# Turning the modulation rows into per-partition columns on the tensor engine (`turn_rows`, used by the start-up and by `mod_chunk`)

A Trainium2 kernel in raw Bass, reviewed for correctness before it was run.

## The reference

~~~python
import jax
import jax.numpy as jnp
from jax import lax
import numpy as np
D_MODEL = 1024
BATCH = 1
SEQ = 128
DEPTH = 2
DEC_BATCH = 1
DEC_SEQ = 512
PAST_LEN = 128
GRID_W = 64
EPS = 1e-6
ADA_CHUNKS = 6
GLA_W = D_MODEL // 4
GLA_DK = 64
GLA_DV = 64
GLA_HEADS = GLA_W // GLA_DV
GLA_RANK = 16
GLA_NORMALIZER = 16.0
GLA_CHUNK = 64
CONV_W = D_MODEL // 4
CONV_GROUPS = 4
CONV_K = 31
HEAD_DIM = 64
ATT_W = D_MODEL // 2
ATT_HEADS = ATT_W // HEAD_DIM
ATT_KV_HEADS = 2
ATT_GROUP = ATT_HEADS // ATT_KV_HEADS
Q_BLOCK = 128
ROPE_THETA = 10000.0
MIX_W = GLA_W + CONV_W + ATT_W
IN_SIZES = (GLA_HEADS * GLA_DK, GLA_HEADS * GLA_DK, GLA_W, GLA_W, GLA_RANK, GLA_RANK,
            CONV_W, CONV_W, ATT_W, ATT_KV_HEADS * HEAD_DIM, ATT_KV_HEADS * HEAD_DIM)
IN_COLS = sum(IN_SIZES)
PEER_HEADS = 8
PEER_NKEYS = 128
PEER_EXPERTS = PEER_NKEYS * PEER_NKEYS
PEER_DKEY = 128
PEER_TOPK = 16
TOKEN_BLOCK = 128
kernel_name = 'hymba_gla_conformer_gqa_peer_diffusion_step'
def rms_norm(x, g):
    xf = x.astype(jnp.float32)
    y = xf * lax.rsqrt(jnp.mean(xf * xf, axis=-1, keepdims=True) + EPS)
    return (y * g.astype(jnp.float32)).astype(x.dtype)
def group_layer_norm(u, g, b):
    bsz, t, ch = u.shape
    uf = u.astype(jnp.float32).reshape(bsz, t, CONV_GROUPS, ch // CONV_GROUPS)
    d = uf - jnp.mean(uf, axis=-1, keepdims=True)
    y = (d * lax.rsqrt(jnp.mean(d * d, axis=-1, keepdims=True) + EPS)).reshape(bsz, t, ch)
    return (y * g.astype(jnp.float32) + b.astype(jnp.float32)).astype(u.dtype)
def rope_axis(x, pos):
    m = x.shape[-1] // 2
    freqs = ROPE_THETA ** (-jnp.arange(m, dtype=jnp.float32) / m)
    ang = pos.astype(jnp.float32)[:, None] * freqs[None, :]
    cos = jnp.cos(ang)[None, :, None, :]
    sin = jnp.sin(ang)[None, :, None, :]
    xf = x.astype(jnp.float32)
    x1, x2 = xf[..., :m], xf[..., m:]
    return jnp.concatenate([x1 * cos - x2 * sin, x1 * sin + x2 * cos], axis=-1).astype(x.dtype)
def rope_2d(x):
    t = x.shape[1]
    rows = t // GRID_W
    pos = jnp.arange(rows * GRID_W)
    half = x.shape[-1] // 2
    return jnp.concatenate([rope_axis(x[..., :half], pos // GRID_W),
                            rope_axis(x[..., half:], pos % GRID_W)], axis=-1)
def attend(q, k, v):
    bsz, t = q.shape[:2]
    nb = t // Q_BLOCK
    qb = q.reshape(bsz, nb, Q_BLOCK, ATT_KV_HEADS, ATT_GROUP, HEAD_DIM).transpose(1, 0, 2, 3, 4, 5)
    def block(qi):
        s = jnp.einsum('bqkgd,bskd->bkgqs', qi, k).astype(jnp.float32)
        p = jax.nn.softmax(s, axis=-1).astype(v.dtype)
        return jnp.einsum('bkgqs,bskd->bqkgd', p, v)
    o = lax.map(block, qb)
    return o.transpose(1, 0, 2, 3, 4, 5).reshape(bsz, t, ATT_W)
def gla_chunk_scan(q, k, v, log_a, s0):
    bsz, t, nh, _ = q.shape
    n = t // GLA_CHUNK
    def chunks(z):
        return z.astype(jnp.float32).reshape(bsz, n, GLA_CHUNK, nh, z.shape[-1]).transpose(1, 0, 3, 2, 4)
    qc, kc, vc = chunks(q), chunks(k), chunks(v)
    bc = jnp.cumsum(chunks(log_a), axis=-2)
    lower = jnp.tril(jnp.ones((GLA_CHUNK, GLA_CHUNK), dtype=bool))
    def step(state, inp):
        qi, ki, vi, bi = inp
        q_dec = qi * jnp.exp(bi)
        k_dec = ki * jnp.exp(-bi)
        a = jnp.where(lower, jnp.einsum('bhid,bhjd->bhij', q_dec, k_dec), 0.0)
        o = jnp.einsum('bhij,bhje->bhie', a, vi) + jnp.einsum('bhid,bhde->bhie', q_dec, state)
        b_last = bi[:, :, -1, :]
        state = state * jnp.exp(b_last)[..., None] + jnp.einsum(
            'bhjd,bhje->bhde', ki * jnp.exp(b_last[:, :, None, :] - bi), vi)
        return state, o
    state, o = lax.scan(step, s0.astype(jnp.float32), (qc, kc, vc, bc))
    o = o.transpose(1, 0, 3, 2, 4).reshape(bsz, t, nh, v.shape[-1])
    return o.astype(q.dtype), state
def dwconv(u, w, b):
    ch = u.shape[-1]
    y = lax.conv_general_dilated(u, w[:, None, :].astype(u.dtype), (1,), [(CONV_K // 2, CONV_K // 2)],
                                 dimension_numbers=('NWC', 'WIO', 'NWC'), feature_group_count=ch)
    return y + b
def peer(h, wq, sub_keys, peer_u, peer_v):
    bsz, t, d = h.shape
    flat = h.reshape(-1, TOKEN_BLOCK, d)
    def block(xb):
        n = xb.shape[0]
        qry = (xb @ wq).reshape(n, PEER_HEADS, 2, PEER_DKEY // 2)
        s1 = jnp.einsum('nhd,hkd->nhk', qry[:, :, 0], sub_keys[:, 0]).astype(jnp.float32)
        s2 = jnp.einsum('nhd,hkd->nhk', qry[:, :, 1], sub_keys[:, 1]).astype(jnp.float32)
        v1, i1 = lax.top_k(s1, PEER_TOPK)
        v2, i2 = lax.top_k(s2, PEER_TOPK)
        cand = (v1[..., :, None] + v2[..., None, :]).reshape(n, PEER_HEADS, PEER_TOPK * PEER_TOPK)
        cidx = (i1[..., :, None] * PEER_NKEYS + i2[..., None, :]).reshape(n, PEER_HEADS, PEER_TOPK * PEER_TOPK)
        sc, pos = lax.top_k(cand, PEER_TOPK)
        idx = jnp.take_along_axis(cidx, pos, axis=-1)
        g = jax.nn.softmax(sc, axis=-1)
        act = jax.nn.gelu(jnp.einsum('nd,nhkd->nhk', xb, peer_u[idx]).astype(jnp.float32), approximate=False)
        w = (g * act).astype(xb.dtype)
        return jnp.einsum('nhk,nhkd->nd', w, peer_v[idx])
    return lax.map(block, flat).reshape(bsz, t, d)
def trunk_layer(x, cvec, p, l, ctx):
    bsz, t, _ = x.shape
    m = jax.nn.silu(cvec) @ p['ada_w'][l] + p['ada_b'][l]
    m = m.reshape(m.shape[:-1] + (1, ADA_CHUNKS, D_MODEL))
    shift1, scale1, gate1, shift2, scale2, gate2 = [m[..., i, :] for i in range(ADA_CHUNKS)]
    h = rms_norm(x, p['norm1_g'][l]) * (1 + scale1) + shift1
    proj = h @ p['w_in'][l]
    gq, gk, gv, gg, gaf, gab, cval, cgate, aq, ak, av = jnp.split(
        proj, np.cumsum(IN_SIZES)[:-1].tolist(), axis=-1)
    def heads(z, dh):
        return z.reshape(bsz, t, -1, dh)
    la_f = jax.nn.log_sigmoid((gaf @ p['gla_a_w_f'][l] + p['gla_a_b_f'][l]).astype(jnp.float32)) / GLA_NORMALIZER
    la_b = jax.nn.log_sigmoid((gab @ p['gla_a_w_b'][l] + p['gla_a_b_b'][l]).astype(jnp.float32)) / GLA_NORMALIZER
    qg = heads(gq, GLA_DK) * (GLA_DK ** -0.5)
    kg = heads(gk, GLA_DK)
    vg = heads(gv, GLA_DV)
    if ctx is None:
        s0_f = jnp.zeros((bsz, GLA_HEADS, GLA_DK, GLA_DV), jnp.float32)
        s0_b = s0_f
    else:
        s0_f, s0_b = ctx[2], ctx[3]
    o_f, s_f = gla_chunk_scan(qg, kg, vg, heads(la_f, GLA_DK), s0_f)
    o_b, s_b = gla_chunk_scan(jnp.flip(qg, 1), jnp.flip(kg, 1), jnp.flip(vg, 1),
                              jnp.flip(heads(la_b, GLA_DK), 1), s0_b)
    o_gla = rms_norm(o_f + jnp.flip(o_b, 1), p['gla_norm_g'][l]) * jax.nn.silu(heads(gg, GLA_DV))
    o_gla = o_gla.reshape(bsz, t, GLA_W)
    u = cval * jax.nn.sigmoid(cgate)
    u = dwconv(u, p['conv_w'][l], p['conv_b'][l])
    u = jax.nn.silu(group_layer_norm(u, p['conv_norm_g'][l], p['conv_norm_b'][l]))
    qa = rms_norm(heads(aq, HEAD_DIM), p['q_norm_g'][l])
    ka = rms_norm(heads(ak, HEAD_DIM), p['k_norm_g'][l])
    va = heads(av, HEAD_DIM)
    if ctx is None:
        keys, vals = ka, va
    else:
        qa = rope_2d(qa)
        keys = jnp.concatenate([ctx[0], rope_2d(ka)], axis=1)
        vals = jnp.concatenate([ctx[1], va], axis=1)
    qa = (qa * (HEAD_DIM ** -0.5)).reshape(bsz, t, ATT_KV_HEADS, ATT_GROUP, HEAD_DIM)
    o_att = attend(qa, keys, vals)
    mix = jnp.concatenate([o_gla, u, o_att], axis=-1) @ p['w_out'][l]
    x = x + gate1 * mix
    h2 = rms_norm(x, p['norm2_g'][l]) * (1 + scale2) + shift2
    x = x + gate2 * peer(h2, p['peer_wq'][l], p['peer_keys'][l], p['peer_u'][l], p['peer_v'][l])
    return x, ka, va, s_f.astype(x.dtype), s_b.astype(x.dtype)
def setup_inputs(seed: int = 0) -> dict:
    key = jax.random.key(seed)
    ks = jax.random.split(key, 32)
    def nrm(k, shape, s):
        return jax.random.normal(k, shape, jnp.float32) * s
    def gain(k, shape):
        return 1.0 + 0.02 * jax.random.normal(k, shape, jnp.float32)
    return {
        'x_prompt': nrm(ks[0], (BATCH, SEQ, D_MODEL), 1.0),
        'x_sample': nrm(ks[1], (DEC_BATCH, DEC_SEQ, D_MODEL), 1.0),
        'c': nrm(ks[2], (DEC_BATCH, D_MODEL), 1.0),
        'cache_k': nrm(ks[3], (DEC_BATCH, DEPTH, PAST_LEN, ATT_KV_HEADS, HEAD_DIM), 1.0),
        'cache_v': nrm(ks[4], (DEC_BATCH, DEPTH, PAST_LEN, ATT_KV_HEADS, HEAD_DIM), 1.0),
        'state_gla': nrm(ks[5], (DEC_BATCH, DEPTH, 2, GLA_HEADS, GLA_DK, GLA_DV), 1.0),
        'c_ctx': nrm(ks[6], (D_MODEL,), 1.0),
        'ada_w': nrm(ks[7], (DEPTH, D_MODEL, ADA_CHUNKS * D_MODEL), 0.5 * D_MODEL ** -0.5),
        'ada_b': nrm(ks[8], (DEPTH, ADA_CHUNKS * D_MODEL), 0.02),
        'norm1_g': gain(ks[9], (DEPTH, D_MODEL)),
        'norm2_g': gain(ks[10], (DEPTH, D_MODEL)),
        'w_in': nrm(ks[11], (DEPTH, D_MODEL, IN_COLS), D_MODEL ** -0.5),
        'gla_a_w_f': nrm(ks[12], (DEPTH, GLA_RANK, GLA_HEADS * GLA_DK), GLA_RANK ** -0.5),
        'gla_a_b_f': nrm(ks[13], (DEPTH, GLA_HEADS * GLA_DK), 0.02),
        'gla_a_w_b': nrm(ks[14], (DEPTH, GLA_RANK, GLA_HEADS * GLA_DK), GLA_RANK ** -0.5),
        'gla_a_b_b': nrm(ks[15], (DEPTH, GLA_HEADS * GLA_DK), 0.02),
        'gla_norm_g': gain(ks[16], (DEPTH, GLA_HEADS, GLA_DV)),
        'conv_w': nrm(ks[17], (DEPTH, CONV_K, CONV_W), CONV_K ** -0.5),
        'conv_b': nrm(ks[18], (DEPTH, CONV_W), 0.02),
        'conv_norm_g': gain(ks[19], (DEPTH, CONV_W)),
        'conv_norm_b': nrm(ks[20], (DEPTH, CONV_W), 0.02),
        'q_norm_g': gain(ks[21], (DEPTH, HEAD_DIM)),
        'k_norm_g': gain(ks[22], (DEPTH, HEAD_DIM)),
        'w_out': nrm(ks[23], (DEPTH, MIX_W, D_MODEL), MIX_W ** -0.5),
        'peer_wq': nrm(ks[24], (DEPTH, D_MODEL, PEER_HEADS * PEER_DKEY), D_MODEL ** -0.5),
        'peer_keys': nrm(ks[25], (DEPTH, PEER_HEADS, 2, PEER_NKEYS, PEER_DKEY // 2), (PEER_DKEY // 2) ** -0.5),
        'peer_u': nrm(ks[26], (DEPTH, PEER_EXPERTS, D_MODEL), D_MODEL ** -0.5),
        'peer_v': nrm(ks[27], (DEPTH, PEER_EXPERTS, D_MODEL), 0.5),
    }
def reference(x_prompt, x_sample, c, cache_k, cache_v, state_gla, c_ctx, ada_w, ada_b, norm1_g, norm2_g,
              w_in, gla_a_w_f, gla_a_b_f, gla_a_w_b, gla_a_b_b, gla_norm_g, conv_w, conv_b,
              conv_norm_g, conv_norm_b, q_norm_g, k_norm_g, w_out, peer_wq, peer_keys, peer_u, peer_v):
    p = {'ada_w': ada_w, 'ada_b': ada_b, 'norm1_g': norm1_g, 'norm2_g': norm2_g, 'w_in': w_in,
         'gla_a_w_f': gla_a_w_f, 'gla_a_b_f': gla_a_b_f, 'gla_a_w_b': gla_a_w_b, 'gla_a_b_b': gla_a_b_b,
         'gla_norm_g': gla_norm_g, 'conv_w': conv_w, 'conv_b': conv_b, 'conv_norm_g': conv_norm_g,
         'conv_norm_b': conv_norm_b, 'q_norm_g': q_norm_g, 'k_norm_g': k_norm_g, 'w_out': w_out,
         'peer_wq': peer_wq, 'peer_keys': peer_keys, 'peer_u': peer_u, 'peer_v': peer_v}
    x = x_prompt
    ks_, vs_, sts_ = [], [], []
    for l in range(DEPTH):
        x, k_l, v_l, sf_l, sb_l = trunk_layer(x, c_ctx, p, l, None)
        ks_.append(k_l)
        vs_.append(v_l)
        sts_.append(jnp.stack([sf_l, sb_l], axis=1))
    y_prompt = x
    new_cache_k = jnp.stack(ks_, axis=1)
    new_cache_v = jnp.stack(vs_, axis=1)
    new_state_gla = jnp.stack(sts_, axis=1)
    x = x_sample
    for l in range(DEPTH):
        ctx = (cache_k[:, l], cache_v[:, l], state_gla[:, l, 0], state_gla[:, l, 1])
        x, _, _, _, _ = trunk_layer(x, c, p, l, ctx)
    y_sample = x
    return (y_prompt, y_sample, new_cache_k, new_cache_v, new_state_gla)
_drawn_inputs = setup_inputs
def setup_inputs(seed=0):
    import zlib
    import numpy as np
    out = dict(_drawn_inputs(seed))
    spreads = {}
    factors = {'cache_k': 4.191,
     'cache_v': 3.635,
     'state_gla': 7.217,
     'norm2_g': 3.152,
     'gla_a_b_f': 8.0,
     'gla_a_b_b': 7.613,
     'gla_norm_g': 7.266,
     'conv_b': 5.72,
     'conv_norm_g': 7.351,
     'conv_norm_b': 7.608,
     'q_norm_g': 8.0,
     'k_norm_g': 3.31}
    for name, (base, spread) in spreads.items():
        noise = np.random.default_rng([zlib.crc32(name.encode()), seed]).standard_normal(out[name].shape)
        drawn = base * np.exp(spread * noise) if base else spread * noise
        out[name] = jnp.asarray(drawn.astype(out[name].dtype))
    for name, factor in factors.items():
        out[name] = (out[name] * factor).astype(out[name].dtype)
    return out
~~~

## The kernel before

This version failed with a data race:

~~~text
PsumBankConflict: PSUM bank conflict (core 0): PE WRITE(ps) and the earlier PE WRITE(ps) both use PSUM bank 4, partitions 0-31, and nothing orders them: the earlier instruction is PE instruction #161 and engine PE is only synchronized with PE instructions through #52. PSUM collision: two Tensor Engine matmuls from different row tiles (stationary operands at SBUF partitions 0 and 32, tiling mode 32x128) write the same PSUM bank quadrant (partitions 0-127 and 0-127) without ordering. The PE array runs different row tiles of one tiling mode concurrently; on trn2 this is NRT error 1004 (PSUM_COLLISION) at 4 or more fp32 columns per matmul and silently wrong sums at 1-2 columns. Order the two with a semaphore wait, or put them on different banks. (neuron-cc's scheduler fences such pairs, in a pass concourse does not run; Tile serializes the accesses to each PSUM bank.)
Prior Instruction I-11254 :  PE Matmult wait:S[m_row_done]>=1 out=[dt.float32@ps_set+2304:[[4096, 128], [1, 2]]] in=[dt.float32@constants_set:[[2642, 2], [1, 2]], dt.float32@arena_set+33800:[[37680, 2], [1, 128]]] start_tensor_calc=True stop_tensor_calc=True tile_size=(32, 128) tile_position=(0, 0) 
Current Instruction I-11255 :  PE Matmult out=[dt.float32@ps_set+2306:[[4096, 128], [1, 2]]] in=[dt.float32@constants_set+84576:[[2642, 2], [1, 2]], dt.float32@arena_set+1239560:[[37680, 2], [1, 128]]] start_tensor_calc=True stop_tensor_calc=True tile_size=(32, 128) tile_position=(32, 0) 
~~~

Parts that the change does not touch are left out, as marked.

~~~python
import numpy as np
import concourse.bass as bass
from concourse import mybir
from contextlib import ExitStack
F32 = mybir.dt.float32
U32 = mybir.dt.uint32
BF16 = mybir.dt.bfloat16
ALU = mybir.AluOpType
ACT = mybir.ActivationFunctionType
AX = mybir.AxisListType
P = 128
D = 1024
KT = D // P
DEPTH = 2
N_SAMPLE, N_PROMPT = 512, 128
NTOK = N_SAMPLE + N_PROMPT
NT = NTOK // P
NT_S = N_SAMPLE // P
CHUNK = 64
NCH = NTOK // CHUNK
TAPS = 31
PAD = TAPS // 2
EPS = 1e-6
NCOLS = 2336
GQ0, GK0, GV0, GG0, GA0, CV0, CG0, AQ0, AK0, AV0 = 0, 256, 512, 768, 1024, 1056, 1312, 1568, 2080, 2208
HEADS, TOPK, NKEYS = 8, 16, 128
EXPERTS = NKEYS * NKEYS
WRING = 3
RING = 8
DIAGS = 4
LIVE = 4
T = 40
C_ID, C_MEAN, C_ROT, C_DUP, C_MASK, C_COS, C_SIN, C_SCAN, C_IOTA, C_ONE, C_EYE2 = (
    0, 128, 256, 384, 640, 896, 1408, 1920, 2560, 2576, 2578)
C_END = 2642
HALF = P // 2
R_CB, R_CNG, R_CNB, R_GLG, R_ABF, R_ABB, R_QG, R_KG, R_END = 62, 64, 66, 68, 70, 72, 74, 75, 76
def group_of(t):
    return 0 if t < NT_S else 1
def build(nc, x_prompt, x_sample, c, cache_k, cache_v, state_gla, c_ctx, ada_w, ada_b, norm1_g, norm2_g,
# ... lines 41 to 44 left out
    with ctx:
        def sb(name, shape, dt=F32):
            return ctx.enter_context(nc.sbuf_tensor(name, shape, dt))
        def sem(name):
            return ctx.enter_context(nc.semaphore(name))
        CST = sb("constants", [P, C_END])
        X = sb("residual", [P, NT, D])
        MOD2 = sb("peer_modulation", [P, 3, 2, D])
        ident = CST[:, C_ID:C_ID + P]
        mean_mat = CST[:, C_MEAN:C_MEAN + P]
        rot_mat = CST[:, C_ROT:C_ROT + P]
        masks = CST[:, C_MASK:C_MASK + 256].rearrange("p (a b) -> p a b", a=2)
        cos_t = CST[:, C_COS:C_COS + N_SAMPLE]
        sin_t = CST[:, C_SIN:C_SIN + N_SAMPLE]
        scan_keep = CST[:, C_SCAN:C_SCAN + NTOK]
        iota16 = CST[:, C_IOTA:C_IOTA + 16]
        eye2 = CST[:, C_EYE2:C_EYE2 + HALF]
        cond = sb("cond", [P, 2, KT])
        cond_s = sb("cond_silu", [P, KT, 32])
# ... lines 64 to 93 left out
        A = sb("arena", [P, 37680])
# ... lines 95 to 104 left out
        HT = at3(6144, KT, NTOK)
# ... lines 106 to 108 left out
        SQ = at(19456, NTOK)
        SD = at(20096, NTOK)
        RT = at(20736, N_SAMPLE)
        CK = at(21248, P)
        KC = at(21376, P)
        CV = at3(21504, 2, NTOK)
        CG = at3(22784, 2, NTOK)
        AQ = at3(24064, 4, NTOK)
        AK = at(26624, NTOK)
        GA = A[0:32, 27264:27904]
        GK = at3(27904, 2, NTOK)
        GQ = at3(29184, 2, NTOK)
        GG = at3(30464, 2, NTOK)
        UPW = N_SAMPLE + N_PROMPT + 4 * PAD
        UP = at3(31744, 2, UPW)
        VT = at3(33144, NT, 384)
        vec_rows = A[0:R_END, 24064:24192]
        CX = at3(11264, 2, NTOK)
        CVAL = at(12544, P)
        KOUT = at(12672, P)
        MIX = at3(6144, KT, NTOK)
        KTD = at3(16512, 2, 768)
        PR = at3(18432, 2, NTOK)
        PRT = at3(19712, 2, NTOK)
        OTOK = at(20992, 512)
        LZ = at3(21504, 4, NTOK)
        ST = A[:, 12544:18176].rearrange("p (i s e) -> p i s e", i=4, s=11)
        LA = at3(0, 4, NTOK)
        KK = at3(20736, 4, NTOK)
        QD = at3(18176, 4, NTOK)
        KD = at3(23296, 4, NTOK)
        KKT = A[:, 35064:37624].rearrange("p (i t f) -> p i t f", i=4, t=NT)
        ATM = A[:, 31744:32768].rearrange("p (r h d i) -> p r h d i", r=2, h=2, d=2)
        OG = at3(20736, 2, NTOK)
        OSQ = at3(22016, 2, NTOK)
        OSD = at3(25856, 2, NTOK)
        CSQ = at3(25856, 2, NTOK)
        WOUT = [at3(0, 4, D), at3(12288, 4, D)]
        TMP = at(34168, D)
        gain2 = at(35192, D)
        xsq = at(11264, D)
        UR = at3(0, RING, D)
        VR = at3(8192, RING, D)
        WQ = at3(16384, KT, D)
        H2 = at3(26624, 2, D)
        H2T = at3(28672, KT, P)
        KRAW = at3(32000, HEADS, P)
        QT = at(29824, P)
        SCC = at3(29952, 2, NKEYS)
        SC2 = at3(30208, 2, NKEYS)
        CAND = at(30464, 256)
        CAND2 = at(30720, 256)
        OH = at(30976, 512)
        DG = at3(31488, DIAGS, HALF)
        KEYS = at3(24576, HEADS, 256)
        PS = ctx.enter_context(nc.psum_tensor("ps", [P, 8, 512], F32))
        PSF = PS[:, :, :].rearrange("p b n -> p (b n)")
# ... lines 166 to 169 left out
        S = {n: sem(n) for n in (
# ... lines 171 to 204 left out
        PH = 3
# ... lines 206 to 208 left out
        BLOCKS = ([(CG[:, 0, :], P, CG0), (CV[:, 0, :], P, CV0), (CG[:, 1, :], P, CG0 + P), (CV[:, 1, :], P, CV0 + P)]
# ... lines 210 to 214 left out
        NB = len(BLOCKS)
        WIDE = 4
        CHUNKS = [(0, 512 * n) for n in range(WIDE, 12)] + [(1, 512 * n) for n in range(12)]
        NC = len(CHUNKS)
        COLS = range(8, 8 + WIDE)
        FIRST_MOD = 3
# ... lines 221 to 224 left out
        IN_PROJECT = NB - FIRST_MOD
# ... lines 226 to 228 left out
        scratch = nc.dram_tensor("modulation_rows", (DEPTH, 2, 6 * D), F32, kind="Internal").ap()
        UNITS = [(AK, R_KG)] + [(AQ[:, j, :], R_QG) for j in range(4)]
        NU = len(UNITS)
        STEPS = [(t, h) for t in range(NT) for h in range(8)]
        NS = len(STEPS)
# ... lines 234 to 248 left out
        UPD = updates()
        NUPD = len(UPD)
        EARLY_TAPS = 18
        VBANK = (4, 5, 6)
        SEGS = ((0, N_SAMPLE, 0), (N_SAMPLE, N_PROMPT, N_SAMPLE + 2 * PAD))
        N_OUT = 10
        GROUPS = range(2)
        block = ctx.enter_context(nc.Block())
        @block.sync
        def _(sp):
# ... lines 259 to 296 left out
            def start():
# ... lines 298 to 300 left out
                sp.dma_start(X[:, NT_S, :], x_prompt[0]).then_inc(S["x_in"], 16)
                sp.dma_start(CST[:, :], consts).then_inc(S["const_in"], 16)
                aw = ada_w[0].rearrange("(p k) n -> p k n", p=P)
                for n in range(WIDE):
                    sp.dma_start(wide_slab[n], aw[:, :, 512 * n:512 * n + 512]).then_inc(wide_in[n], 16)
                    if n == 0:
                        sp.dma_start(ada_bias, ada_b[0:1, 0:2 * D]).then_inc(S["adab_in"], 16)
                for l in range(DEPTH):
                    sp.dma_start(gain_col[:, l, :], norm1_g[l].rearrange("(k p) -> p k", p=P),
                                 allow_slow_non_contiguous=True).then_inc(S["gain1_in"], 16)
                for b in range(WRING):
                    load_block(0, b)
                sp.wait_ge(S["m_ps"], WIDE)
                load_vectors(0)
            def project(l):
                if l:
                    sp.wait_ge(S["phase"], 4 * PH * l)
                wi = w_in[l].rearrange("(k p) n -> p k n", p=P)
                sp.dma_start(w_v[:, :, 0:256], wi[:, :, GV0:GV0 + 256]).then_inc(S["wv_in"], 16)
                sp.dma_start(w_v[:, :, 256:384], wi[:, :, AV0:AV0 + P]).then_inc(S["wv_in"], 16)
                for b in range(NB):
                    if b + WRING < NB:
                        sp.wait_ge(S["proj_ps"], NB * l + b + 1)
                        load_block(l, b + WRING)
                    if b == 0:
                        sp.wait_ge(S["ht_ps"], NT * l + NT)
                        sp.dma_start(CVAL, cache_v[0, l].rearrange("s h d -> s (h d)")).then_inc(S["misc_in"], 16)
                        sp.wait_ge(S["zeros_ready"], 1)
                        for dr, w in enumerate((gla_a_w_f, gla_a_w_b)):
                            sp.dma_start(gla_w[16 * dr:16 * dr + 16, dr, :], w[l]).then_inc(S["misc_in"], 16)
                    if l == 0 and b == 1:
                        load_chunk(0)
                    if l == 0 and in_project(b) is not None:
                        chunk_done(in_project(b))
                sp.wait_ge(S["kout_ready"], l + 1)
                sp.dma_start(new_k[0, l].rearrange("s h d -> s (h d)"), KOUT).then_inc(S["out_done"], 16)
                sp.wait_ge(S["vt_ready"], NT * (l + 1))
                sp.dma_start(new_v[0, l].rearrange("s h d -> s (h d)"), VT[:, NT_S, 256:384])\
                    .then_inc(S["out_done"], 16)
                if l == 0:
                    for n in range(IN_PROJECT, NC):
                        chunk_done(n)
                    sp.wait_ge(S["mod_out"], 64 * stored(NC))
                load_rows(l, GATE1.unsqueeze(1), 2, 1, "gate_in")
                load_rows(l, MOD2[:, :, :, :], 3, 3, "mod2_in")
            def gla(l):
                sp.wait_ge(S["st_zero"], l + 1)
                for i in range(4):
                    for hb in range(2):
                        q = slice(64 * hb, 64 * hb + 64)
                        sp.dma_start(ST[q, i, 0 if i < 2 else 7, q],
                                     state_gla[0, l, i // 2, 2 * (i % 2) + hb]).then_inc(S["st_in"], 16)
                sp.wait_ge(S["st_ready"], NUPD * (l + 1))
                for i in range(4):
                    for hb in range(2):
                        q = slice(64 * hb, 64 * hb + 64)
                        sp.dma_start(new_state[0, l, i // 2, 2 * (i % 2) + hb],
                                     ST[q, i, 10, q]).then_inc(S["out_done"], 16)
            def out_project(l):
                sp.wait_ge(S["og_ps"], 2 * NT * (l + 1))
                wo = w_out[l].rearrange("(k p) n -> p k n", p=P)
                sp.dma_start(WOUT[0], wo[:, 0:4, :]).then_inc(wout_in[0], 16)
                sp.dma_start(gain2, norm2_g[l:l + 1, :].to_broadcast([P, D])).then_inc(S["gain2_in"], 16)
                for s in range(2):
                    sp.dma_start(KRAW[:, :, 64 * s:64 * s + 64],
                                 peer_keys[l, :, s].rearrange("h k d -> k h d")).then_inc(S["keys_in"], 16)
                sp.wait_ge(S["out_done"], 16 * N_OUT * (l + 1))
                sp.wait_ge(S["phase"], 4 * (PH * l + 2))
                sp.dma_start(WOUT[1], wo[:, 4:8, :]).then_inc(wout_in[1], 16)
                sp.dma_start(WQ, peer_wq[l].rearrange("(k p) n -> p k n", p=P)).then_inc(S["wq_in"], 16)
            def peer(l):
                if l + 1 == DEPTH:
                    return
                sp.wait_ge(S["q_ps"], HEADS * NT * (l + 1))
                for b in range(WRING):
                    load_block(l + 1, b)
                load_vectors(l + 1)
            start()
            for l in range(DEPTH):
                for stage in (project, gla, out_project, peer):
                    stage(l)
            for t in range(NT):
                sp.wait_ge(S["y_ready"], NT * (DEPTH - 1) + t + 1)
                dst = y_sample[0, P * t:P * t + P, :] if t < NT_S else y_prompt[0]
                sp.dma_start(dst, X[:, t, :]).then_inc(S["out_done"], 16)
            sp.wait_ge(S["out_done"], 16 * (N_OUT * DEPTH + NT))
        @block.gpsimd
        def _(pool):
            u_rows = peer_u.rearrange("l e d -> (l e) d")
            v_rows = peer_v.rearrange("l e d -> (l e) d")
            pool.memset(cond_s[:, :, :], 0.0).then_inc(S["cond_zero"], 1)
            pool.memset(gla_w[:, :, :], 0.0).then_inc(S["zeros_ready"], 1)
            for l in range(DEPTH):
                if l == 0:
                    pool.wait_ge(S["m_row_done"], WIDE)
                pool.memset(UP[:, :, :], 0.0)
                pool.wait_ge(S["vec_ready"], l + 1)
                pool.wait_ge(S["ht_ps"], NT * l + NT)
                pool.drain().then_inc(S["pad_ready"], 1)
                pool.wait_ge(S["proj_ev"], NB * l + 2)
                for o, n, q in SEGS:
                    pool.tensor_tensor(UP[:, 0, q + PAD:q + PAD + n], CV[:, 0, o:o + n], CG[:, 0, o:o + n], ALU.mult)
                for j in range(TAPS):
                    pool.drain()
                    w = vec[:, j:j + 1]
                    for o, n, q in SEGS:
                        src = UP[:, 0, q + j:q + j + n]
                        if j == 0:
                            pool.tensor_scalar(CX[:, 0, o:o + n], src, w, vec[:, R_CB:R_CB + 1], ALU.mult, ALU.add)
                        else:
                            pool.tensor_scalar(CV[:, 0, o:o + n], src, w, None, ALU.mult)
                    if j:
                        pool.drain()
                        pool.tensor_tensor(CX[:, 0, :], CX[:, 0, :], CV[:, 0, :], ALU.add)
                pool.drain().then_inc(S["conv_done"], 1)
                phase_end(pool, PH * l + 1)
                pool.wait_ge(S["out_done"], 16 * (N_OUT * l + 2))
                pool.memset(ST[:, :, :, :], 0.0).then_inc(S["st_zero"], 1)
                phase_end(pool, PH * l + 2)
                pool.memset(KEYS[:, :, :], 0.0).then_inc(S["keys_zero"], 1)
                pool.wait_ge(S["mix_ps"], NT * (l + 1))
                pool.wait_ge(S["res_done"], NT * (l + 1))
                pool.wait_ge(S["ss2_done"], 2 * (l + 1))
                def gather_u(g, k):
                    n = T * l + g
                    if k == 0:
                        pool.wait_ge(S["idx_ready"], n + 1)
                    if n * TOPK + k >= RING:
                        pool.wait_ge(S["u_free"], n * TOPK + k + 1 - RING)
                    pool.indirect_dma_start(UR[:, k % RING, :], None, u_rows,
                                            bass.IndirectOffsetOnAxis(ap=rows[:, g % LIVE, k:k + 1], axis=0))\
                        .then_inc(u_in[k % RING], 16)
                def gather_v(g, k):
                    n = T * l + g
                    if n * TOPK + k >= RING:
                        pool.wait_ge(S["v_free"], n * TOPK + k + 1 - RING)
                    pool.indirect_dma_start(VR[:, k % RING, :], None, v_rows,
                                            bass.IndirectOffsetOnAxis(ap=rows[:, g % LIVE, k:k + 1], axis=0))\
                        .then_inc(v_in[k % RING], 16)
                for k in range(TOPK):
                    gather_u(0, k)
                for g in range(T):
                    for k in range(TOPK):
                        if g + 1 < T:
                            gather_u(g + 1, k)
                        gather_v(g, k)
                phase_end(pool, PH * l + 3)
        @block.tensor
        def _(pe):
            def mm(out, lhsT, rhs, start=True, stop=True):
                return pe.matmul(out, lhsT, rhs, start=start, stop=stop)
            def wide(out, lhsT, rhs, start=True, stop=True):
                mm(out[:, 0:512], lhsT, rhs[:, 0:512], start, stop)
                return mm(out[:, 512:NTOK], lhsT, rhs[:, 512:NTOK], start, stop)
            def start():
                pe.wait_ge(S["const_in"], 16)
                for t in range(2):
                    h_transposes(0, t)
                pe.wait_ge(S["cond_ready"], 2)
                pe.wait_ge(S["adab_in"], 16)
                for n in range(WIDE):
                    pe.wait_ge(wide_in[n], 16)
                    for k in range(KT):
                        for j in range(4):
                            mm(PS[32 * j:32 * j + 32, 4 + n, 0:P], cond_s[:, k, :], wide_slab[n][:, k, P * j:P * j + P],
                               k == 0, False)
                    for j in range(4):
                        m = mm(PS[32 * j:32 * j + 2, 4 + n, 0:P], CST[0:1, C_ONE:C_ONE + 2],
                               ada_bias[:, 512 * n + P * j:512 * n + P * j + P], False, True)
                    m.then_inc(S["m_ps"], 1)
                for n in range(WIDE):
                    pe.wait_ge(S["m_row_done"], n + 1)
                    turn_rows(m_first[:, n, :], 4 + n)
            def turn_rows(rows_of, bank):
                for j in range(4):
                    q = slice(32 * j, 32 * j + 2)
                    m = mm(PS[:, bank, 256 + 2 * j:258 + 2 * j], rows_of[q, :], CST[q, C_ID + 32 * j:C_ID + 32 * j + 2])
                m.then_inc(S["mc_ps"], 1)
            def mod_chunk(bank, n):
                pe.wait_ge(slab_in, 64 * (n + 1))
                pe.wait_ge(S["m_row_done"], WIDE + n)
                if n - 1 in COLS:
                    turn_rows(m_chunk, bank)
                    pe.wait_ge(S["mc_done"], n - COLS[0])
                for k in range(KT):
                    for j in range(4):
                        mm(PS[32 * j:32 * j + 32, bank, 0:P], cond_s[:, k, :],
                           ada_slab[j // 2][:, k, P * (j % 2):P * (j % 2) + P], k == 0, False)
                for j in range(4):
                    m = mm(PS[32 * j:32 * j + 2, bank, 0:P], CST[0:1, C_ONE:C_ONE + 2],
                           ada_slab[j // 2][0:1, KT, P * (j % 2):P * (j % 2) + P], False, True)
                m.then_inc(S["m_ps"], 1)
            def h_transposes(l, t):
                pe.wait_ge(S["h_ready"], NT * l + t + 1)
                if t >= 2:
                    pe.wait_ge(S["ht_act"], NT * l + t - 1)
                    pe.wait_ge(S["ht_dve"], NT * l + t - 1)
                for k in range(KT):
                    m = pe.transpose(pair(t % 2)[:, P * k:P * k + P], hbuf[:, t % 2, P * k:P * k + P], ident)
                m.then_inc(S["ht_ps"], 1)
            def project(l):
                pe.wait_ge(S["vec_in"], 16 * 12 * (l + 1))
                if l == 0:
                    pe.wait_ge(S["mc_ready"], 1)
                pe.transpose(PS[:, 4, 0:R_END], vec_rows, CST[0:R_END, C_ID:C_ID + R_END]).then_inc(S["vec_ps"], 1)
                pe.wait_ge(S["ck_in"], 16 * (l + 1))
                pe.transpose(PS[:, 5, 0:P], CK, ident).then_inc(S["kc_ps"], 1)
                for t in range(0 if l else 2, NT):
                    h_transposes(l, t)
                pe.wait_ge(S["ht_act"], NT * l + NT)
                pe.wait_ge(S["ht_dve"], NT * l + NT)
                pe.wait_ge(S["vec_ready"], l + 1)
                pe.wait_ge(S["kc_ready"], l + 1)
                def variance(u):
                    pe.wait_ge(S["sq_ready"], NU * l + u + 1)
                    if u:
                        pe.wait_ge(S["sd_ready"], NU * l + u)
                    wide(pair(0), mean_mat, SQ).then_inc(S["var_ps"], 1)
                def rotated(u):
                    pe.wait_ge(S["n_ready"], NU * l + u + 1)
                    if u:
                        pe.wait_ge(S["rope_done"], NU * l + u)
                    mm(PS[:, 2, :], rot_mat, UNITS[u][0][:, 0:N_SAMPLE]).then_inc(S["rot_ps"], 1)
                for b, (_, w, _c) in enumerate(BLOCKS):
                    pe.wait_ge(win_in[b % WRING], 16 * (len(range(b % WRING, NB, WRING)) * l + b // WRING + 1))
                    if b >= 2:
                        pe.wait_ge(S["proj_ev"], NB * l + b - 1)
                    for k in range(KT):
                        m = wide(pair(2 + b % 2)[0:w], win[b % WRING][:, k, 0:w], HT[:, k, :], k == 0, k == KT - 1)
                    m.then_inc(S["proj_ps"], 1)
                    if 0 <= b - 5 < NU:
                        variance(b - 5)
                    if 0 <= b - 7 < NU:
                        rotated(b - 7)
                    if 11 <= b < 15:
                        i = b - 11
                        if i == 0:
                            pe.wait_ge(S["misc_in"], 48 * (l + 1))
                            pe.wait_ge(S["sd_ready"], NU * (l + 1))
                            pe.wait_ge(S["proj_ev"], NB * l + 10)
                        else:
                            pe.wait_ge(S["z_ready"], 4 * l + i)
                        wide(pair(0), gla_w[:, i // 2, P * (i % 2):P * (i % 2) + P], GA).then_inc(S["z_ps"], 1)
                    if b == 13:
                        pe.wait_ge(S["rope_done"], NU * (l + 1))
                        pe.transpose(PS[:, 2, 0:P], AK[:, N_SAMPLE:NTOK], ident).then_inc(S["kout_ps"], 1)
                    if l == 0 and in_project(b) is not None:
                        mod_chunk(3, in_project(b))
            def attention(l):
                def scores(i):
                    t, h = STEPS[i]
                    if i >= 2:
                        pe.wait_ge(S["p_ready"], NS * l + i - 1)
                    q = slice(64 * (h % 2), 64 * (h % 2) + 64)
                    k0, nk = keys_of(t)
                    for a in range(0, nk, 512):
                        b = min(nk, a + 512)
                        m = mm(pair(i % 2)[:, a:b], AQ[q, h // 2, P * t:P * t + P], KTD[q, h // 4, k0 + a:k0 + b])
                    m.then_inc(S["s_ps"], 1)
                def evacuated(i):
                    pe.wait_ge(S["pt_dve" if i % 2 else "pt_act"], NS // 2 * l + i // 2 + 1)
                def transposes(i):
                    pe.wait_ge(S["p_ready"], NS * l + i + 1)
                    if i >= 1:
                        evacuated(i - 1)
                    for s in range(keys_of(STEPS[i][0])[1] // P):
                        m = pe.transpose(pair(2)[:, P * s:P * s + P], PR[:, i % 2, P * s:P * s + P], ident)
                    m.then_inc(S["pt_ps"], 1)
                def values(i):
                    t, h = STEPS[i]
                    evacuated(i)
                    if h == 0 and t:
                        pe.wait_ge(S["o_ready"], NT * l + t)
                    v = vals_of(t)
                    for s, vt in enumerate(v):
                        m = mm(PS[:, 6, 64 * h:64 * h + 64], PRT[:, i % 2, P * s:P * s + P],
                               vt[:, 64 * (h // 4):64 * (h // 4) + 64], s == 0, s == len(v) - 1)
                    m.then_inc(S["o_ps"], 1)
                def out_transposes(t):
                    pe.wait_ge(S["o_ready"], NT * l + t + 1)
                    if l == 0:
                        pe.wait_ge(S["m_row_done"], WIDE + min(NC, IN_PROJECT + (8 * t + 9) // 4 + 1))
                    if t:
                        pe.wait_ge(S["ot_ready"], NT * l + t)
                    for j in range(4):
                        m = pe.transpose(PS[:, 7, P * j:P * j + P], OTOK[:, P * j:P * j + P], ident)
                    m.then_inc(S["ot_ps"], 1)
                pe.wait_ge(S["rope_done"], NU * (l + 1))
                pe.wait_ge(S["z_ready"], 4 * (l + 1))
                pe.wait_ge(S["kout_ready"], l + 1)
                for kv in range(2):
                    dup = CST[:, C_DUP + P * kv:C_DUP + P * kv + P]
                    o = pair(kv)
                    mm(o[:, 0:512], dup, AK[:, 0:512])
                    mm(o[:, 512:640], dup, KC)
                    mm(o[:, 640:768], dup, AK[:, N_SAMPLE:NTOK]).then_inc(S["dup_ps"], 1)
                def values_projection(t):
                    if t >= 3:
                        pe.wait_ge(S["vt_ready"], NT * l + t - 2)
                    for k in range(KT):
                        m = mm(PS[:, VBANK[t % 3], 0:384], HT[:, k, P * t:P * t + P], w_v[:, k, :], k == 0, k == KT - 1)
                    m.then_inc(S["vt_ps"], 1)
                pe.wait_ge(S["wv_in"], 32 * (l + 1))
                pe.wait_ge(S["proj_ev"], NB * (l + 1))
                for t in range(NT - 2):
                    values_projection(t)
                pe.wait_ge(S["dup_ready"], 2 * (l + 1))
                pe.wait_ge(S["misc_in"], 48 * (l + 1))
                for i in range(NS + 4):
                    if i < NS:
                        scores(i)
                    if i < 2:
                        values_projection(NT - 2 + i)
                    if i == 2:
                        pe.wait_ge(S["vt_ready"], NT * (l + 1))
                    if 2 <= i < NS + 2:
                        transposes(i - 2)
                    if l == 0 and in_attention(i) is not None:
                        if i >= 12:
                            pe.wait_ge(S["ot_ready"], (i - 12) // 8 + 1)
                        mod_chunk(7, in_attention(i))
                    if 3 <= i < NS + 3:
                        values(i - 3)
                    if i >= 11 and i % 8 == 3:
                        out_transposes((i - 11) // 8)
            def gla_out(l, s):
                hp, t = s // NT, s % NT
                pe.wait_ge(S["atm_ready"], 2 * NT * l + s + 1)
                o = pair(hp)
                for n, (dr, ch) in enumerate(((0, 2 * t), (0, 2 * t + 1), (1, 2 * t), (1, 2 * t + 1))):
                    i = 2 * dr + hp
                    cols = slice(64 * ch, 64 * ch + 64)
                    mm(o[:, cols], ST[:, i, ch, :], QD[:, i, cols], n == 0, False)
                for hb in range(2):
                    head = 2 * hp + hb
                    for dr in range(2):
                        m = mm(o[64 * hb:64 * hb + 64, P * t:P * t + P], VT[:, t, 64 * head:64 * head + 64],
                               ATM[:, s % 2, hb, dr, :], False, dr == 1)
                m.then_inc(S["og_ps"], 1)
            def gla(l):
                for ct in range(2):
                    wide(pair(ct), mean_mat, CX[:, ct, :]).then_inc(S["cx_mean"], 1)
                for ct in range(2):
                    pe.wait_ge(S["cx_sq"], 2 * l + ct + 1)
                    wide(zp(ct), mean_mat, CSQ[:, ct, :]).then_inc(S["cx_var"], 1)
                for i in range(4):
                    if i < 2:
                        pe.wait_ge(S["cx_sd"], 2 * l + i + 1)
                    pe.wait_ge(S["qk_ready"], 4 * l + i + 1)
                    for t in range(NT):
                        m = pe.transpose(zp(i)[:, P * t:P * t + P], KK[:, i, P * t:P * t + P], ident)
                    m.then_inc(S["kk_ps"], 1)
                pe.wait_ge(S["kk_ready"], 4 * l + 4)
                for u, (i, ch, _n) in enumerate(UPD):
                    if u >= 8:
                        pe.wait_ge(S["st_ready"], NUPD * l + u - 7)
                    q = slice(64 * (ch % 2), 64 * (ch % 2) + 64)
                    mm(PS[:, u % 8, 0:P], KKT[q, i, ch // 2, :],
                       VT[q, ch // 2, P * (i % 2):P * (i % 2) + P]).then_inc(S["dS_ps"], 1)
                pe.wait_ge(S["st_ready"], NUPD * (l + 1))
                for s in range(2 * NT):
                    hp, t = s // NT, s % NT
                    if s >= 2:
                        pe.wait_ge(S["atm_ready"], 2 * NT * l + s - 1)
                    cols = slice(P * t, P * t + P)
                    for hb in range(2):
                        q = slice(64 * hb, 64 * hb + 64)
                        for dr in range(2):
                            i = 2 * dr + hp
                            m = mm(PS[:, 4 + 2 * (s % 2) + hb, P * dr:P * dr + P], KD[q, i, cols], QD[q, i, cols])
                    m.then_inc(S["a_ps"], 1)
                    if s >= 1:
# ... lines 673 to 677 left out
            def tile_transposes(l, t):
# ... lines 679 to 682 left out
                for part in range(2):
                    for k in range(4):
                        c = P * (4 * part + k)
                        m = pe.transpose(PS[:, 7, P * k:P * k + P], H2[:, t % 2, c:c + P], ident)
                    m.then_inc(S["h2t_ps"], 1)
                    pe.wait_ge(S["h2t_ready"], 2 * n + part + 1)
            def query(l, g):
# ... lines 690 to 693 left out
                for k in range(KT):
                    m = mm(PS[:, 6, 0:P], WQ[:, k, P * h:P * h + P], H2T[:, k, :], k == 0, k == KT - 1)
                m.then_inc(S["q_ps"], 1)
            def key_scores(l, g):
                pe.wait_ge(S["q_ready"], T * l + g + 1)
                if T * l + g:
                    pe.wait_ge(S["sc_now"], T * l + g)
                mm(PS[:, 6, 128:384], QT, KEYS[:, g % HEADS, :]).then_inc(S["sc_ps"], 1)
            def out_project(l):
                def mix(t, half):
# ... lines 704 to 707 left out
                    for k in range(4):
                        for hf in range(2):
                            m = mm(pair(t % 2)[:, 512 * hf:512 * hf + 512], MIX[:, 4 * half + k, P * t:P * t + P],
                                   WOUT[half][:, k, 512 * hf:512 * hf + 512], half + k == 0, half == 1 and k == 3)
                    if half:
# ... lines 713 to 717 left out
                for h in range(HEADS):
                    m = pe.transpose(pair(2)[:, P * h:P * h + P], KRAW[:, h, :], ident)
                m.then_inc(S["keys_ps"], 1)
                pe.wait_ge(S["keys_ready"], l + 1)
# ... lines 722 to 733 left out
            def peer(l):
# ... lines 735 to 737 left out
                for g in range(T):
# ... lines 739 to 743 left out
                    for k in range(0, TOPK, 2):
# ... lines 745 to 752 left out
                        for cc in range(2):
                            c = slice(512 * cc, 512 * cc + 512)
                            for turn in range(2):
                                for src in (slice(0, HALF), slice(HALF, P)):
                                    dst = slice(HALF, P) if (src.start == 0) == (turn == 1) else slice(0, HALF)
                                    m = mm(PS[dst, 4 * turn + cc, :], DG[src, (k + turn) % DIAGS, :],
                                           VR[src, (k + turn) % RING, c], h == 0 and k == 0,
                                           turn == 1 and h == HEADS - 1 and k == TOPK - 2)
                                if cc:
                                    m.then_inc(S["v_free"], 1)
                    if h == HEADS - 1:
                        pe.wait_ge(S["turned_out"], NT * l + t + 1)
                        for cc in range(2):
                            for dst in (slice(0, HALF), slice(HALF, P)):
                                m = mm(PS[dst, cc, :], ident[:, HALF - dst.start:P - dst.start],
                                       TMP[:, 512 * cc:512 * cc + 512], False, True)
                        m.then_inc(S["acc_ps"], 1)
# ... lines 770 to 780 left out
        def _(act):
            st = Steps(act, "act")
            def start():
# ... lines 784 to 787 left out
                act.wait_ge(S["x_in"], 32)
            def mod_rows(bank, n):
                if n - 1 in COLS:
                    c = n - 1 - COLS[0]
                    act.wait_ge(S["mc_ps"], WIDE + c + 1)
                    act.activation(mod_col[:, 1, 4 * c:4 * c + 4, :],
                                   PS[:, bank, 256:264].rearrange("p (j g) -> p j g", j=4), ACT.Copy)\
                        .then_inc(S["mc_done"], 1)
                act.wait_ge(S["m_ps"], WIDE + n + 1)
                act.wait_ge(S["mod_out"], 64 * stored(n))
                act.activation(m_chunk, PS[:, bank, 0:P], ACT.Copy).then_inc(S["m_row_done"], 1)
            def project(l):
                for t in range(NT):
# ... lines 801 to 1031 left out
        def _(dve):
# ... lines 1033 to 1134 left out
            def gla(l):
# ... lines 1136 to 1170 left out
                for u, (i, ch, nxt) in enumerate(UPD):
# ... lines 1172 to 1174 left out
                    for hb in range(2):
                        q = slice(64 * hb, 64 * hb + 64)
                        ins = stt(ST[q, i, nxt, q], ST[q, i, ch, q], e_last[q, i, ch:ch + 1],
                                  PS[q, u % 8, q], ALU.mult, ALU.add)
# ... lines 1179 to 1312 left out
def shape_constants():
    t = np.zeros((P, C_END), np.float32)
    p = np.arange(P)
    t[:, C_ID:C_ID + P] = np.eye(P)
    t[:, C_MEAN:C_MEAN + P] = (p[:, None] // 64 == p[None, :] // 64) / 64.0
    low = p % 32 < 16
# ... lines 1319 to 1335 left out
_INS = ['x_prompt', 'x_sample', 'c', 'cache_k', 'cache_v', 'state_gla', 'c_ctx', 'ada_w', 'ada_b', 'norm1_g',
        'norm2_g', 'w_in', 'gla_a_w_f', 'gla_a_b_f', 'gla_a_w_b', 'gla_a_b_b', 'gla_norm_g', 'conv_w', 'conv_b',
        'conv_norm_g', 'conv_norm_b', 'q_norm_g', 'k_norm_g', 'w_out', 'peer_wq', 'peer_keys', 'peer_u', 'peer_v']
_OUTS = [(1, 128, 1024), (1, 512, 1024), (1, 2, 128, 2, 64), (1, 2, 128, 2, 64), (1, 2, 2, 4, 64, 64)]
def kernel(**inputs):
# ... lines 1341 to 1346 left out
    for name in _INS:
        a = _np.ascontiguousarray(inputs[name])
        arrays[f"in_{name}"] = a
        args.append(nc.dram_tensor(f"in_{name}", a.shape, _mybir.dt.from_np(a.dtype), kind="ExternalInput").ap())
    arrays["in_consts"] = shape_constants()
    args.append(nc.dram_tensor("in_consts", (P, C_END), F32, kind="ExternalInput").ap())
    for i, shape in enumerate(_OUTS):
        args.append(nc.dram_tensor(f"out_{i}", shape, F32, kind="ExternalOutput").ap())
# ... lines 1355 to 1358 left out
~~~

## The change

The modulation chunks come out of the PE as pairs of rows at partitions 0, 32, 64 and 96, and the first norm needs them as columns. `turn_rows` now does this with one full-height matmul. The whole 128-row tile is the stationary operand, and the columns of the identity at 32j and 32j+1 are the moving operand, so the eight wanted rows land as a [128, 4, 2] block in columns 256 to 263 of the bank. One instruction on one row tile replaces four matmuls on four row tiles that wrote the same bank.

~~~diff
--- before.py
+++ after.py
@@ -471,11 +471,10 @@
                 for n in range(WIDE):
                     pe.wait_ge(S["m_row_done"], n + 1)
                     turn_rows(m_first[:, n, :], 4 + n)
             def turn_rows(rows_of, bank):
-                for j in range(4):
-                    q = slice(32 * j, 32 * j + 2)
-                    m = mm(PS[:, bank, 256 + 2 * j:258 + 2 * j], rows_of[q, :], CST[q, C_ID + 32 * j:C_ID + 32 * j + 2])
+                m = mm(PS[:, bank, 256:264].rearrange("p (j g) -> p j g", j=4), rows_of,
+                       ident.rearrange("p (j c) -> p j c", j=4)[:, :, 0:2])
                 m.then_inc(S["mc_ps"], 1)
             def mod_chunk(bank, n):
                 pe.wait_ge(slab_in, 64 * (n + 1))
                 pe.wait_ge(S["m_row_done"], WIDE + n)
~~~

## The check

The check is the build for the chip, then a run in the instruction-level simulator with its race detector on. The run must end, and the outputs must be finite and agree with the reference within bounds. The ways it can end:

A. it passes
B. a data race: two accesses to the same memory (SBUF, PSUM or DRAM) that nothing orders, a PSUM bank conflict among them
C. a semaphore race: a wait that different increments can meet, or an increment or clear that is not ordered with a wait and can change what the wait sees
D. deadlock or hang: instructions wait on each other for ever, whether the build finds the cycle, the simulator stops, or the run times out
E. NaN or inf turns up in an output or on the way
F. wrong values: finite, but they differ from the reference by more than the check allows
G. a read of memory that was never written or still holds another tile's data, or an access out of bounds
H. the build refuses the kernel: no space, an operand or instruction that the hardware rules do not allow, or a check of the builder such as low-precision accumulation
I. the chip stops the program with an error

## The review, before the run

**The reported fault.** The four K=2 matmuls used row tiles 0, 32, 64 and 96 and wrote one bank with nothing between them. The PSUM page of the Trainium skill says that two TensorE writes from different row tiles of one tiling mode into one bank and quadrant collide. The new instruction has K=128 and M=128, so it is a single tile at (0, 0), and that pair no longer exists.

**Arithmetic and shapes.** `ident.rearrange("p (j c) -> p j c", j=4)[:, :, 0:2]` is [128, 4, 2] and selects identity columns 32j+g. The result is out[m, j, g] = sum over p of rows[p, m]·I[p, 32j+g] = rows[32j+g, m], the same value at the same column 256+2j+g as before. The output view is also [128, 4, 2], eight fp32 inside one bank. ACT reads it with the same `(j g)` split into `mod_col`.

**Rows that were not read before.** The contraction now takes in rows 32j+2 to 32j+31, and a NaN there would survive multiplication by zero.
- Those PSUM rows are written: `mm(PS[32 * j:32 * j + 32, ...], cond_s[:, k, :], ...)` covers all 32 rows of each quadrant with `k == 0` as start.
- `cond_s` is cleared by `pool.memset(cond_s[:, :, :], 0.0)` and only two of its columns should carry data, so the rows are finite zeros.
- The bias matmul adds only to the first two rows of each quadrant and leaves the zeros alone.
- For `m_chunk` the copy is whole: `act.activation(m_chunk, PS[:, bank, 0:P], ACT.Copy)`.
- The copy into `m_first` is not shown. If it took only the row pairs, the other rows would be unwritten memory. This is the place that deserves the least trust. The 32-wide zero padding makes a full-tile copy the natural form.

**Bank order at the start.** `pe.wait_ge(S["m_row_done"], n + 1)` puts each turn after the evacuation of bank 4+n, and that follows all matmuls of chunk n. Four turns go to banks 4 to 7, one each. `project(0)` waits for `mc_ready` before it writes bank 4.

**Bank order in `mod_chunk`.** The wait for `WIDE + n` covers the copy of chunk n-1. The turn then writes bank 3, ACT reads it and raises `mc_done`, and PE waits for `n - COLS[0]`. With n = 9..12 that is 1..4, matching one increment per turn. The blocks appear to be 16 (four conv, five attention, one rank block, six GLA), so `IN_PROJECT` is 13 and every turn is in bank 3.

**Semaphore counts.** `mc_ps` still rises once per call: four at the start, then four more. ACT waits for `WIDE + c + 1`, that is 5..8.

**Reuse of the row tile.** ACT overwrites `m_chunk` only after `m_ps` reaches `WIDE + n + 1`, and PE raises that after the turn in its in-order stream. `m_first` (arena 33800) lies under VT, whose evacuation follows `vt_ps`, later in the PE stream than the turn.

**Written bits.** `start=True` clears the bank's bits. The old group has already been read, and the next chunk opens with `k == 0`, so nothing accumulates across the turn.

**Other row-tiled matmuls, which the stopped run had not reached.**
- `scores` alternates row tile and bank pair together.
- The state updates use eight banks in turn and wait on `st_ready` before reuse.
- The `a_ps` matmuls choose the bank by `hb`.
- In `peer`, turn 0 and turn 1 send the two halves to separate quadrants of separate banks.

None of these repeats the fault. The hand-over of bank 3 from the last in-project chunk to `dup` rests on ACT's order for `z_ready` or `kout_ready`, which is out of view.

**Build.** A three-dimensional moving operand and output are ordinary access patterns with partitions in dim 0, and N=8 is far below 512.

**Numerics.** One product by 1.0 plus zeros gives the same values as before.

Chances: A 76%, B 9%, C 1%, D 2%, E 2%, F 4%, G 3%, H 2%, I 1%.

Forecast: A

## The result

The version failed with a data race.

~~~text
PsumBankConflict: PSUM bank conflict (core 0): Activation READ(ps) and the earlier PE WRITE(ps) both use PSUM bank 3, partitions 0-31, and nothing orders them: the earlier instruction is PE instruction #948 and engine Activation is only synchronized with PE instructions through #942. Two engines may not access one 2048-byte PSUM bank within the same 32-partition quadrant at the same time, reads included and whether or not their bytes overlap (here partitions 0-127 on PE and 0-127 on Activation): the bank is one single-ported RAM per partition and the hardware does not arbitrate. On trn2 the NEFF runs to completion and NRT reports TRAINIUM_NC_ERROR_TYPE_PSUM_COLLISION (NRT_EXEC_COMPLETED_WITH_ERR, code 1004), a colliding read can return corrupted data and a colliding Activation or DVE write is mostly dropped; measured for every pairing of a PE write, an Activation read or write and a DVE read or write in one block, clean across quadrants and across banks. Order the two with a semaphore wait, or put them on different banks. (neuron-cc's scheduler fences such pairs, in a pass concourse does not run; Tile serializes the accesses to each PSUM bank.)
Prior Instruction I-12148 :  PE Matmult out=[dt.float32@ps_set+1664:[[4096, 128], [1, 128]]] in=[dt.float32@arena_set+27136:[[37680, 128], [1, 128]], dt.float32@constants_set+512:[[2642, 128], [1, 128]]] start_tensor_calc=True stop_tensor_calc=True tile_size=(128, 128) tile_position=(0, 0)  update:S[dup_ps]++1
Current Instruction I-23239 : ACT Activation wait:S[mod_out]>=512 out=[dt.float32@arena_set+37496:[[37680, 128], [1, 128]]] in=[dt.float32@ps_set+1536:[[4096, 128], [1, 128]], 0, 1, 0] func=ActivationFunctionType.Copy  update:S[m_row_done]++1
~~~

## The repair

A later version passed the same check. Against the failing version:

~~~diff
--- before.py
+++ after.py
@@ -581,18 +581,20 @@
                         pe.wait_ge(S["m_row_done"], WIDE + min(NC, IN_PROJECT + (8 * t + 9) // 4 + 1))
                     if t:
                         pe.wait_ge(S["ot_ready"], NT * l + t)
                     for j in range(4):
                         m = pe.transpose(PS[:, 7, P * j:P * j + P], OTOK[:, P * j:P * j + P], ident)
                     m.then_inc(S["ot_ps"], 1)
                 pe.wait_ge(S["rope_done"], NU * (l + 1))
                 pe.wait_ge(S["z_ready"], 4 * (l + 1))
                 pe.wait_ge(S["kout_ready"], l + 1)
+                if l == 0:
+                    pe.wait_ge(S["m_row_done"], WIDE + IN_PROJECT)
                 for kv in range(2):
                     dup = CST[:, C_DUP + P * kv:C_DUP + P * kv + P]
                     o = pair(kv)
                     mm(o[:, 0:512], dup, AK[:, 0:512])
                     mm(o[:, 512:640], dup, KC)
                     mm(o[:, 640:768], dup, AK[:, N_SAMPLE:NTOK]).then_inc(S["dup_ps"], 1)
                 def values_projection(t):
                     if t >= 3:
                         pe.wait_ge(S["vt_ready"], NT * l + t - 2)
~~~

## Why

**Which instructions.** The earlier instruction writes `ps_set+1664`, 128 columns wide, and raises `dup_ps`. Its stationary operand is at constants+512, which is `C_DUP + P` (384+128), so this is kv = 1. Its moving operand is at arena+27136, which is `AK[:, N_SAMPLE:NTOK]` (26624+512). The line is `mm(o[:, 640:768], dup, AK[:, N_SAMPLE:NTOK])` with `o = pair(1)`. Since 1024+640 = 1664, it lies in bank 3 (columns 1536 to 2047).

The current instruction reads `ps_set+1536`, 128 columns, and raises `m_row_done`. It is `act.activation(m_chunk, PS[:, bank, 0:P], ACT.Copy)` in `mod_rows` with bank 3, the evacuation of a modulation chunk.

**Which chunk.** `mod_chunk` waits near its top with `pe.wait_ge(S["m_row_done"], WIDE + n)`, so PE starts chunk n only after chunk n-1 has been copied out. When PE reaches `dup`, only the last chunk in the projection, n = IN_PROJECT-1, can still be in bank 3. No later chunk follows before `dup` to carry that wait for it. The next `mod_chunk` comes inside the attention loop.

**What PE waits for instead.** Before `dup` there are three waits: `rope_done`, `z_ready` and `kout_ready`.
- PE already waits for `rope_done` at the full count at b = 13.
- `kout_ready` answers the transpose issued at b = 13.
- The fourth `z_ready` answers the matmul of b = 14.

`IN_PROJECT = NB - FIRST_MOD` puts one chunk after each block from b = 3 on. With 16 blocks (part of the list is left out) the last chunk follows b = 15, after all of that work. Nothing in the PE stream makes any of the three waits depend on its evacuation, and the tool confirms that nothing does.

ACT waits for `m_ps`, which covers the chunk's own last bias matmul, and for `mod_out>=512`. The tool has ACT synchronized with PE through #942 and the `dup` write at #948. Six matmuls apart is exactly the two trips of three `dup` matmuls.

**More than a shared bank.** `mm(o[:, 512:640], dup, KC)` at kv = 1 writes columns 1536 to 1663, the very columns ACT reads. The tool lists the PE write as the earlier event. In that order `m_chunk` would hold duplicated cached keys in place of modulation rows.

**The change under review.** It is not the cause. The waits and `dup` lines are the same before it. The earlier run stopped at the matmul after PE #161, long before #948. The later version keeps the new `turn_rows` and passes, which also settles the review's doubt about unread rows of `m_first`.

**The repair.** It adds `pe.wait_ge(S["m_row_done"], WIDE + IN_PROJECT)` before the `dup` loop. Each evacuation raises `m_row_done` once, so chunk IN_PROJECT-1 brings it to that value. The increment sits on the copy itself, so PE cannot write bank 3 until the read is complete. This is a cure and not a silencing. `if l == 0:` fits, because `mod_chunk` is called only in layer 0. The rest of the printed hunk is context. The kv = 0 trip uses banks 0 and 1 and did not need the wait.

**Not settled.** The evidence does not show how long ACT was held by `mod_out`, nor whether the final values would have failed the comparison.

## On a chip

Yes, whenever the timing brings the two together. The PSUM page of the Trainium skill says a PE write against a ScalarE read in one bank and quadrant at the same time raises PSUM_COLLISION (1004) and can return wrong data. By the code, `mm(o[:, 512:640], dup, KC)` can also overwrite the rows before ACT copies them, which spoils a modulation chunk even without an exact overlap in time.

## The review in hindsight

The review reached the right place and left it open: "The hand-over of bank 3 from the last in-project chunk to `dup` rests on ACT's order for `z_ready` or `kout_ready`, which is out of view." It then gave B 9% and forecast A.

ACT's order was indeed not printed, but the PE stream already weighed heavily against safety. The work behind `kout_ready` is issued at b = 13 and the last matmul behind `z_ready` at b = 14. On the review's own count of 16 blocks, the last chunk comes after both, at b = 15. Only an order on the evacuating engines that held one of those evacuations back behind the copy of the last chunk could have helped.

"Bank order in `mod_chunk`" checked one chunk against the next, and the turn between them. It did not ask which line plays that part when `dup` is the next user. `out_transposes` shows the missing form for bank 7: an explicit `m_row_done` wait before the bank passes to another use.

Least trust went to the copy into `m_first`, which the later passing run shows to be sound. The analysis of `turn_rows` itself was right.

## What to carry to other kernels

When a producer loop protects a PSUM bank by waiting for the previous evacuation at the top of each trip, the last trip has no follower. Look at the next user of the bank and find the wait that counts that last evacuation. A wait on other results stands in for it only if program order or a semaphore puts those results after that evacuation. When a run stopped at its first conflict, the code beyond that point is unchecked, so the fix of the reported pair says nothing about later bank hand-overs.
